# A change to a kernel

A Trainium2 kernel in Tile for eight cores. Each change is traced through the code before it is run; then its result is given, and at the end why.

## The inputs

From the reference program:

~~~python
D_MODEL = 1024
BATCH = 1
SEQ = 256
DEPTH = 2
D_MIX = D_MODEL
HEAD_DIM = 64
N_Q_HEADS = 8
N_KV_HEADS = 2
GQA_GROUP = N_Q_HEADS // N_KV_HEADS
D_ATTN = N_Q_HEADS * HEAD_DIM
D_KV = N_KV_HEADS * HEAD_DIM
WINDOW = 128
ATT_BLOCK = 128
N_BUCKETS = 32
MAX_DISTANCE = 128
D_CONV = D_MIX // 4
CONV_WIDTH = 3
D_SGU = D_MIX // 4
SGU_GROUPS = 4
SGU_GROUP_DIM = D_SGU // SGU_GROUPS
SGU_CHUNK = 128
IN_SPLITS = (D_ATTN, D_KV, D_KV, D_CONV, D_CONV, D_CONV, D_SGU, D_SGU)
D_IN = D_ATTN + 2 * D_KV + 3 * D_CONV + 2 * D_SGU
PEER_HEADS = 8
PEER_TOPK = 16
N_KEYS = 128
N_EXPERTS = N_KEYS * N_KEYS
PEER_QDIM = 256
PEER_HALF = PEER_QDIM // 2
PEER_TOKEN_BLOCK = 128
EPS = 1e-6
NEG_INF = -1e30
kernel_name = "hybrid_conv_swa_sgu_peer_adaln"
_drawn_inputs = setup_float32
def setup_float32(seed: int = 0) -> dict:
    key = jax.random.key(0)
    ks = jax.random.split(key, 20)
    f32 = jnp.float32
    nrm = lambda k, shape, s: jax.random.normal(k, shape, f32) * s
    return {
        "x": nrm(ks[0], (BATCH, SEQ, D_MODEL), 1.0),
        "c": nrm(ks[1], (BATCH, D_MODEL), 1.0),
        "rel_bias": nrm(ks[2], (N_BUCKETS, N_Q_HEADS), 0.5),
        "w_ada": nrm(ks[3], (DEPTH, D_MODEL, 6 * D_MODEL), 0.5 * D_MODEL ** -0.5),
        "b_ada": nrm(ks[4], (DEPTH, 6 * D_MODEL), 0.02),
        "norm1_g": 1.0 + nrm(ks[5], (DEPTH, D_MODEL), 0.02),
        "norm2_g": 1.0 + nrm(ks[6], (DEPTH, D_MODEL), 0.02),
        "w_in": nrm(ks[7], (DEPTH, D_MODEL, D_IN), D_MODEL ** -0.5),
        "q_norm_g": 1.0 + nrm(ks[8], (DEPTH, HEAD_DIM), 0.02),
        "k_norm_g": 1.0 + nrm(ks[9], (DEPTH, HEAD_DIM), 0.02),
        "attn_sink": nrm(ks[10], (DEPTH, N_Q_HEADS), 0.5),
        "conv_w": nrm(ks[11], (DEPTH, CONV_WIDTH, D_CONV), CONV_WIDTH ** -0.5),
        "sgu_w": nrm(ks[12], (DEPTH, SGU_GROUPS, SGU_CHUNK, SGU_CHUNK), SGU_CHUNK ** -0.5),
        "sgu_b": 1.0 + nrm(ks[13], (DEPTH, SGU_GROUPS, SGU_CHUNK), 0.02),
        "out_norm_g": 1.0 + nrm(ks[14], (DEPTH, D_MIX), 0.02),
        "w_out": nrm(ks[15], (DEPTH, D_MIX, D_MODEL), D_MIX ** -0.5),
        "peer_wq": nrm(ks[16], (DEPTH, D_MODEL, PEER_HEADS * PEER_QDIM), D_MODEL ** -0.5),
        "peer_sub_keys": nrm(ks[17], (DEPTH, PEER_HEADS, 2, N_KEYS, PEER_HALF), PEER_HALF ** -0.5),
        "peer_down": nrm(ks[18], (DEPTH, N_EXPERTS, D_MODEL), D_MODEL ** -0.5),
        "peer_up": nrm(ks[19], (DEPTH, N_EXPERTS, D_MODEL), 0.5 * PEER_HEADS ** -0.5),
    }
def setup_float32(seed=0):
    import zlib
    import numpy as np
    out = dict(_drawn_inputs(seed))
    spreads = {}
    factors = {'norm1_g': 5.384,
     'norm2_g': 8.0,
     'q_norm_g': 8.0,
     'k_norm_g': 8.0,
     'attn_sink': 8.0,
     'sgu_b': 8.0,
     'out_norm_g': 6.218}
    for name, (base, spread) in spreads.items():
        noise = np.random.default_rng([zlib.crc32(name.encode()), seed]).standard_normal(out[name].shape)
        drawn = base * np.exp(spread * noise) if base else spread * noise
        out[name] = __import__('jax').numpy.asarray(drawn.astype(out[name].dtype))
    for name, factor in factors.items():
        out[name] = (out[name] * factor).astype(out[name].dtype)
    return out
def setup_inputs():
    return {k: jnp.asarray(v).astype(jnp.bfloat16) for k, v in setup_float32(0).items()}
~~~

## The kernel

This version passes the check below. Parts that the changes do not touch are left out, as marked.

~~~python
import math
import numpy as np
import concourse.bass as bass
import concourse.tile as tile
from concourse import mybir
F32 = mybir.dt.float32
BF = mybir.dt.bfloat16
U32 = mybir.dt.uint32
A = mybir.AluOpType
AF = mybir.ActivationFunctionType
AX = mybir.AxisListType
GROUPS = [list(range(8))]
MESH = ("core_a", "core_b", "hbm")
EPS = 1e-6
NEG = -1e30
S = 256
L = 2
def input_shard_spec():
    return {
        "rel_bias": (None, MESH),
        "norm1_g": (None, MESH),
        "norm2_g": (None, MESH),
        "attn_sink": (None, MESH),
        "conv_w": (None, None, MESH),
# ... lines 25 to 32 left out
def _buckets():
    d = np.arange(128)
    r = np.log(np.maximum(d, 1).astype(np.float32) / np.float32(16)) / np.float32(math.log(128 / 16))
    large = np.minimum(16 + (r * np.float32(16)).astype(np.int32), 31)
    return np.where(d < 16, d, large)
def kernel(tc, ins, outs):
    nc = tc.nc
# ... lines 40 to 50 stand in the diff
    ind = np.zeros((128, 3), np.float32)
    ind[:64, 0] = 1.0 / 512
    ind[64:96, 1] = 1.0 / 256
    ind[96:, 2] = 1.0 / 256
    kc = np.zeros((2, 16, 16), np.float32)
    kc[0] = np.arange(16)[:, None] * 16
    kc[1] = np.arange(16)[:, None]
    cpack = np.concatenate(
        [
            np.eye(128, dtype=np.float32),
            np.full((128, 1), EPS, np.float32),
            ind,
            blk,
            np.triu(np.ones((128, 128), np.float32)),
            np.tile(kc.reshape(1, 512), (128, 1)),
# ... lines 66 to 69 left out
    code = [b for b in range(16)]
# ... lines 71 to 74 left out
    ipack = np.concatenate(
        [np.arange(128), np.arange(128), np.array(code), np.full(16, 0xF0), np.full(16, 0x0F)]
    ).astype(np.int32)
    ipack = np.tile(ipack[None, :], (128, 1))
    NIP = ipack.shape[1]
# ... lines 80 to 86 stand in the diff
        cst = st.enter_context(tc.tile_pool(name="cst", bufs=1))
        wp = st.enter_context(tc.tile_pool(name="wp", bufs=1))
        stg = st.enter_context(tc.tile_pool(name="stg", bufs=4))
        big = st.enter_context(tc.tile_pool(name="big", bufs=1))
# ... lines 91 to 101 stand in the diff
            return psb.tile([128, 512 if dt == F32 else 1024], dt, name=name, tag="b")
        tables6 = lambda: ACT.preload_act_table_set("natural_log_exp_and_others")
        tables6()
        rowsA = cst.tile([16, 128], BF, name="rowsA")
# ... lines 106 to 114 stand in the diff
        def load_ada(l, m):
            w = big.tile([128, 8, 128], BF, name="wada", tag=f"up{6 * l + m}")
# ... lines 117 to 125 stand in the diff
            SP.dma_start(t[:], ins["x"][0, i * 128 : i * 128 + 128, :])
            xt.append(t)
        win, wo, wq, skn, sgn, upt, dnT = {}, {}, {}, {}, {}, {}, {}
        def load_win(l):
            w = wp.tile([128, 8, 384], BF, name="win")
            src = ins["w_in"][l, :, :].rearrange("(k p) c -> p k c", p=128)
# ... lines 132 to 142 left out
            ]:
                off = SP.snap(off)
                SP.dma_start(w[:, :, o : o + n], src[:, :, bass.ds(off, n)])
            win[l] = w
        def load_wo(l):
            w = wp.tile([128, 8, 128], BF, name="wo")
# ... lines 149 to 156 left out
            w = wp.tile([128, 8, 256], BF, name="wq")
# ... lines 158 to 162 left out
        def load_experts(l):
# ... lines 164 to 175 left out
            for e in range(16):
                t = big.tile([128, 1024], BF, name="up", tag=f"up{e}")
                SP.dma_start(t[:], ins["peer_up"][l, e * 128 : (e + 1) * 128, :])
                upt[l, e] = t
        load_win(0)
        ident = cp[:, 0:128]
        epsc = cp[:, 128:129]
        indc = cp[:, 129:132]
        blkm = cp[:, 132:260]
        triu = cp[:, 260:388]
        ACT.dma_start(cp[:, 129:NCP], d_cpack[:, 129:NCP])
        ip = cst.tile([128, NIP], mybir.dt.int32, name="ip")
        ACT.dma_start(ip[:], d_ipack[:, :])
        idx7 = ip[:, 0:256]
        codes = ip[:, 256 : 256 + NCD]
        abmask = ip[:, 256 + NCD : 256 + NCD + 32]
        identb = cst.tile([128, 128], BF, name="identb")
        V.tensor_copy(identb[:], ident)
# ... lines 194 to 200 stand in the diff
            return v
        vecA = rows_to_cols(rowsA, 16, "vecA")
        cs = cst.tile([128, 8], F32, name="cs")
        ce = cst.tile([128, 8], F32, name="ce")
        ACT.activation(ce[:], vecA[:, 0:8], AF.Exp, scale=-1.0)
        V.tensor_scalar(ce[:], ce[:], 1.0, None, op0=A.add)
        V.reciprocal(ce[:], ce[:])
        V.tensor_mul(cs[:], vecA[:, 0:8], ce[:])
        chl = cst.tile([128, 8, 2], BF, name="chl")
        V.tensor_copy(chl[:, :, 0], cs[:])
# ... lines 211 to 217 stand in the diff
            V.tensor_add(t[:], p[:, 0:1], bvec[:, m : m + 1])
            V.tensor_add(mod[:, l, m : m + 1], p[:, 1:2], t[:])
        a1 = cst.tile([128, L], F32, name="a1")
        a2 = cst.tile([128, L], F32, name="a2")
        sa = cst.tile([128, 2], F32, name="sa")
        do_mod(0, 1, vecA[:, 8:14])
        V.scalar_tensor_tensor(sa[:, 1:2], mod[:, 0, 1:2], 1.0, vecA[:, 14:15], op0=A.add, op1=A.mult)
        do_mod(0, 0, vecA[:, 8:14])
        V.tensor_copy(sa[:, 0:1], mod[:, 0, 0:1])
        def allgather(src, dst, pattern="R p f -> S p R f"):
            with tc.collective(replica_groups=GROUPS, shared_outs=[dst], sems=1) as cc:
                inc = cc.remote_dma_broadcast_einops(dst, src, remote_sem=cc.sems[0], repeat=pattern)
                cc.wait_inc(cc.sems[0], inc, acquire=[dst])
        def alltoall(src, dst, pattern):
            with tc.collective(replica_groups=GROUPS, shared_outs=[dst], sems=1) as cc:
                inc = cc.remote_dma_broadcast_einops(dst, src, remote_sem=cc.sems[0], rearrange=pattern)
# ... lines 234 to 239 stand in the diff
            p = tbank("px", BF)
            for k in range(8):
                PE.transpose(p[:, k * 128 : k * 128 + 128], xt[i][:, k * 128 : (k + 1) * 128], identb[:])
            V.tensor_copy(xTall[:, :, i * 128 : i * 128 + 128], p[:].rearrange("p (a b) -> p a b", b=128))
            junk = big.tile([128, 1024], BF, name="junk", tag="dnT11")
            ACT.activation(junk[:], xt[i][:], AF.Square, accum_out=ssx[:, i : i + 1])
# ... lines 246 to 257 stand in the diff
            V.tensor_copy(shf[:, j, :], src)
# ... lines 259 to 264 stand in the diff
        xn = big.tile([128, 2, 128], BF, name="xn", tag="dnT15")
        SP.dma_start(xn[:], ins["x"][0, :, bass.ds(pid * 128, 128)].rearrange("(a p) d -> p a d", p=128))
        ACT.dma_start(rowsB[6:8, :], ins["norm2_g"][:, :])
        SP.dma_start(rowsB[8:10, 0:64], ins["out_norm_g"][:, bass.ds(pid * 64, 64)])
        SP.dma_start(rowsB[8:10, 64:96], ins["out_norm_g"][:, bass.ds(pid * 32 + 512, 32)])
        SP.dma_start(rowsB[8:10, 96:128], ins["out_norm_g"][:, bass.ds(pid * 32 + 768, 32)])
# ... lines 271 to 300 stand in the diff
        ong = lambda l: vecB[:, 8 + l : 9 + l]
        cwv = lambda l, j: vecB[64:96, 12 + 3 * l + j : 13 + 3 * l + j]
        gqk = cst.tile([64, L], F32, name="gqk")
        gk0 = cst.tile([64, L], F32, name="gk0")
        V.tensor_copy(gk0[:], vecB[64:128, 10:12])
        V.tensor_mul(gqk[:], vecB[0:64, 10:12], gk0[:])
        sgbf = cst.tile([1, L, 128], F32, name="sgbf")
        V.tensor_copy(sgbf[:], sgb[:])
        load_wo(0)
        load_wq(0)
# ... lines 311 to 317 stand in the diff
            t = wk.tile([128, 128], F32, name="xT")
            V.tensor_copy(t[:], px[:, i * 128 : (i + 1) * 128])
            xT.append(t)
        kcb = cst.tile([128, 2, 16, 16], BF, name="kcb")
# ... lines 322 to 330 stand in the diff
                PE.matmul(p[:, c * 128 : (c + 1) * 128], onesf[:], dg[:], start=True, stop=True)
            if scale is None:
                ACT.copy(dst, p[:, 0 : n * 128])
# ... lines 334 to 340 stand in the diff
                        p[:, 0:n], sh(k)[:, h : h + 1].broadcast_to([128, 128]), W(k),
                        start=h == 0 and k == 0, stop=h == 1 and k == 7,
                    )
            o = wk.tile([128, n], F32, name=name)
# ... lines 345 to 357 stand in the diff
            V.tensor_scalar(pay[:, 0:128], xt[:], a, None, op0=A.mult)
# ... lines 359 to 367 stand in the diff
            allgather(payf[:, 0:W], Uf[:])
            return Uf
        class Tok:
            pass
        def recv_u(Uf, name):
            o = Tok()
            o.f = Uf
            b = Uf[:].bitcast(BF)
            o.hi = b[:, :, 0:128]
            o.lo = b[:, :, 128:256]
            ss = wk.tile([128, 1], F32, name="ss" + name)
            V.tensor_reduce(ss[:], Uf[:, :, 128], axis=AX.X, op=A.add)
            o.r = wk.tile([128, 1], F32, name="r" + name)
            o.ln = wk.tile([128, 1], F32, name="ln" + name)
            ACT.activation(o.ln[:], ss[:], AF.Ln, bias=epsc, scale=1.0 / 1024)
            ACT.activation(o.r[:], o.ln[:], AF.Exp, scale=-0.5)
            return o
        def prep_proj(l):
            W = win[l]
            sh = lambda k: shl[:, l, k, :]
            o = Tok()
# ... lines 389 to 395 stand in the diff
            o.kn = wk.tile([64, S], F32, name="kn")
            o.vt = wk.tile([128, 2, 128], F32, name="vt")
# ... lines 398 to 418 stand in the diff
            qn = wk.tile([64, 128], F32, name="qn")
# ... lines 420 to 428 stand in the diff
            nm = wk.tile([128, 1], F32, name="nm")
            V.tensor_reduce(nm[:], lg[:, 0 : w + 1], axis=AX.X, op=A.max, negate=True)
# ... lines 431 to 475 stand in the diff
            cb = wk.tile([128, 128], F32, name="cb")
            cv = wk.tile([128, 128], F32, name="cv", tag="rsqk")
            ACT.copy(zc[64:96, :], xc[32:64, :])
            ACT.copy(cb[64:96, :], xc[0:32, :])
            V.tensor_mul(z[64:96, zs : zs + 128], zc[64:96, :], xc[64:96, :])
            V.tensor_scalar(cv[64:96, :], z[64:96, zs - 2 : zs + 126], cwv(l, 0), None, op0=A.mult)
            for j in (1, 2):
                V.scalar_tensor_tensor(
# ... lines 484 to 535 stand in the diff
                        pbq[:, 2 * p : 2 * p + 2], wq[l][:, k, p * 128 : p * 128 + 128], shl[:, 2 + l, k, :],
                        start=k == 0, stop=k == 7,
                    )
            bq = wk.tile([128, 2], F32, name="bq")
            V.tensor_reduce(bq[:], pbq[:, 0:4].rearrange("p (a b) -> p a b", b=2), axis=AX.X, op=A.add)
# ... lines 541 to 583 stand in the diff
            s2 = wk.tile([128, 2, 128], F32, name="s2")
            for p in range(2):
                V.max(tv[:, p, 0:8], s[:, p, :])
            for p in range(2):
# ... lines 588 to 593 stand in the diff
                V.tensor_tensor(
                    cd[:, o : o + n * m].rearrange("p (a b) -> p a b", b=m),
                    tv[:, 0, lo : lo + n].unsqueeze(2).broadcast_to([128, n, m]),
                    tv[:, 1, 0:m].unsqueeze(1).broadcast_to([128, n, m]),
                    op=A.add,
                )
                o += n * m
            V.scalar_tensor_tensor(
                cd[:].bitcast(I32), cd[:].bitcast(I32), -256, codes, op0=A.bitwise_and, op1=A.bitwise_or
            )
            bv = wk.tile([128, 16], F32, name="bv")
            cd2 = wk.tile([128, NCD], F32, name="cd2")
# ... lines 606 to 611 stand in the diff
            ACT.activation(th[:], bv[:], AF.Tanh, bias=nb[:], scale=rh[:])
            ab = wk.tile([128, 2, 16], I32, name="ab")
            V.tensor_tensor(
                ab[:], bv[:].bitcast(I32).unsqueeze(1).broadcast_to([128, 2, 16]),
                abmask.rearrange("p (a b) -> p a b", a=2), op=A.bitwise_and,
            )
            ti = wk.tile([128, 2, 16], I32, name="ti")
            V.tensor_scalar(ti[:], tv[:].bitcast(I32), 127, None, op0=A.bitwise_and)
            abf = wk.tile([128, 2, 16], BF, name="abf")
# ... lines 621 to 626 stand in the diff
            lt = wk.tile([128, 3, 16], F32, name="lt")
            V.tensor_reduce(lt[:, 0:2, :], eq[:].rearrange("p a k s -> p a s k"), axis=AX.X, op=A.add)
            de = wk.tile([128, 16], F32, name="de")
            V.tensor_scalar(de[:], th[:], -1.0, 1.0, op0=A.mult, op1=A.add)
            V.reciprocal(de[:], de[:])
            ge = wk.tile([128, 16], F32, name="ge")
            gs = wk.tile([128, 1], F32, name="gs")
            V.scalar_tensor_tensor(ge[:], th[:], 1.0, de[:], op0=A.add, op1=A.mult)
# ... lines 635 to 657 stand in the diff
                dst = Gs[:, :, c * 4 : c * 4 + 4]
                if c % 2 == 0:
                    ACT.copy(dst, pg[:].rearrange("p (t i) -> p i t", t=4))
                else:
# ... lines 662 to 671 stand in the diff
            for k in range(8):
                ACT.activation(h2[:, k, :], ht[:, k, :], AF.Identity, bias=shf[:, 2 + l, k : k + 1])
            at = wk.tile([128, 16, 128], BF, name="at")
            for q in range(4):
                pa = bbank("pa")
                for e in range(4):
                    for k in range(8):
                        PE.matmul(
# ... lines 680 to 684 left out
        def expert_out(l, i, at, GA, x2):
            WT = wk.tile([128, 16, 128], BF, name="WT", tag="J")
            for h in range(2):
                V.tensor_tensor(
                    WT[:, 8 * h : 8 * h + 8, :].rearrange("p i (r t) -> p i r t", t=16),
                    GA[:, :, 128 * h : 128 * h + 128].rearrange("p r (i t) -> p i r t", t=16),
                    at[:, 8 * h : 8 * h + 8, :].rearrange("p i (r t) -> p i r t", t=16),
                    op=A.mult,
                )
            pt = wk.tile([128, 8, 128], BF, name="pt", tag="Gs")
            for hb in range(2):
                pu = bbank("pu")
                for d in range(4):
                    db = hb * 4 + d
                    for e in range(16):
                        PE.matmul(
# ... lines 701 to 703 left out
                if hb == 0:
                    ACT.copy(pt[:, 0:4, :], pu[:].rearrange("p (a b) -> p a b", a=4))
                else:
                    V.tensor_copy(pt[:, 4:6, :], pu[:, 0:256].rearrange("p (a b) -> p a b", a=2))
# ... lines 708 to 714 stand in the diff
            V.scalar_tensor_tensor(x3[:], pr_[:, 0:128], mod[:, l, 5:6], x2[:], op0=A.mult, op1=A.add)
            return x3
        U = []
        for i in range(2):
            o = Tok()
            o.hi = U0[:, :, 0, i * 128 : i * 128 + 128]
            o.lo = U0[:, :, 1, i * 128 : i * 128 + 128]
# ... lines 722 to 731 stand in the diff
                for m in range(6):
# ... lines 733 to 771 stand in the diff
~~~

## The check

Each version is built for the chip and then run in the instruction-level simulator with its race detector on. The run must end, and the outputs must be finite and agree with the reference within bounds. A version can fail by a data race, a semaphore race, a deadlock, NaN or inf, wrong values, a read of memory that it has not written, or a refusal by the build. The simulator fills memory that was never written with NaN and refuses most reads of bytes that still belong to an earlier tile. Tile gives a tile its slot at its first write; tiles of one tag take their slots in the order in which the code first writes them, while other ready work may be reordered; a deadlock over slots is found when the kernel is built.

## Change 1, to the kernel above

~~~diff
--- before.py
+++ after.py
@@ -40,11 +40,11 @@
     V, ACT, PE, PO, SP = nc.vector, nc.scalar, nc.tensor, nc.gpsimd, nc.sync
     out = outs[0]
     bk = _buckets()
-    oh = np.zeros((32, 384), np.float32)
-    ermask = np.full((1, 384), NEG, np.float32)
+    oh = np.zeros((33, 384), np.float32)
+    oh[32, :] = NEG
     for xx in range(128, 256):
         oh[bk[255 - xx], xx] = 1.0
-        ermask[0, xx] = 0.0
+        oh[32, xx] = 0.0
     blk = np.zeros((128, 128), np.float32)
     blk[:64, :64] = 1.0 / 64
     blk[64:, 64:] = 1.0 / 64
@@ -80,7 +80,6 @@
     d_cpack = nc.inline_tensor(cpack, name="cpack")
     d_ipack = nc.inline_tensor(ipack, name="ipack")
     d_oh = nc.inline_tensor(oh, name="ohb")
-    d_erm = nc.inline_tensor(ermask, name="ermask")
     d_ext = nc.dram_tensor("er_scratch", [128, 384], F32)
     from contextlib import ExitStack
     with ExitStack() as st:
@@ -91,11 +90,13 @@
         rcv = st.enter_context(tc.tile_pool(name="rcv", bufs=2))
         wk = st.enter_context(tc.tile_pool(name="wk", bufs=2))
         w1 = st.enter_context(tc.tile_pool(name="w1", bufs=1))
-        pss = st.enter_context(tc.tile_pool(name="pss", bufs=4, space=bass.MemoryType.PSUM))
+        pss = st.enter_context(tc.tile_pool(name="pss", bufs=1, space=bass.MemoryType.PSUM))
         pst = st.enter_context(tc.tile_pool(name="pst", bufs=2, space=bass.MemoryType.PSUM))
         psb = st.enter_context(tc.tile_pool(name="psb", bufs=2, space=bass.MemoryType.PSUM))
-        def bank(name, dt=F32):
-            return pss.tile([128, 512 if dt == F32 else 1024], dt, name=name, tag="s")
+        def mbank(i, name):
+            return pss.tile([128, 512], F32, name=name, tag=f"m{i}")
+        def sbank(i, name, dt=F32):
+            return pss.tile([128, 512 if dt == F32 else 1024], dt, name=name, tag=f"s{i}")
         def tbank(name, dt=F32):
             return pst.tile([128, 512 if dt == F32 else 1024], dt, name=name, tag="t")
         def bbank(name, dt=F32):
@@ -106,9 +107,8 @@
         rowsB = cst.tile([18, 128], BF, name="rowsB")
         cp = cst.tile([128, NCP], F32, name="cp")
         V.memset(rowsB[:], 0.0)
-        ACT.dma_start(rowsA[0:8, :], ins["c"][0, :].rearrange("(a b) -> a b", b=128))
-        ACT.dma_start(cp[:, 0:129], d_cpack[:, 0:129])
-        ACT.dma_start(rowsA[14:16, :], ins["norm1_g"][:, :])
+        ohs = big.tile([33, 384], F32, name="ohs", tag="dnT12")
+        rb = cst.tile([32, 1], BF, name="rb")
         pid = SP.partition_id()
         src_b = lambda l: ins["b_ada"][l, :].rearrange("(m d) -> m d", m=6)[:, bass.ds(pid * 128, 128)]
         wada = {}
@@ -117,9 +117,14 @@
             src = ins["w_ada"][l, :, :].rearrange("(k p) (m d) -> m p k d", p=128, m=6)
             SP.dma_start(w[:], src[m][:, :, bass.ds(pid * 128, 128)])
             wada[l, m] = w
+        ACT.dma_start(rowsA[0:8, :], ins["c"][0, :].rearrange("(a b) -> a b", b=128))
+        ACT.dma_start(rowsA[14:16, :], ins["norm1_g"][:, :])
+        ACT.dma_start(cp[:, 0:129], d_cpack[:, 0:129])
+        ACT.dma_start(rb[:], ins["rel_bias"][:, :])
+        ACT.dma_start(ohs[:], d_oh[:, :])
+        SP.dma_start(rowsA[8:14, :], src_b(0))
         load_ada(0, 1)
         load_ada(0, 0)
-        SP.dma_start(rowsA[8:14, :], src_b(0))
         xt = []
         for i in range(2):
             t = big.tile([128, 1024], BF, name="xt", tag=f"up{12 + i}")
@@ -194,7 +199,7 @@
         onesf = cst.tile([128, 128], F32, name="onesf")
         V.memset(onesf[:], 1.0)
         def rows_to_cols(rows, n, name):
-            p = bank("pr", BF)
+            p = tbank("pr", BF)
             PE.transpose(p[:, 0:n], rows[:, :], identb[0:n, 0:n])
             v = cst.tile([128, n], F32, name=name)
             V.tensor_copy(v[:], p[:, 0:n])
@@ -211,7 +216,7 @@
         V.tensor_sub(chl[:, :, 1], cs[:], chl[:, :, 0])
         mod = cst.tile([128, L, 6], F32, name="mod")
         def do_mod(l, m, bvec):
-            p = bank("pmod")
+            p = tbank("pmod")
             for k in range(8):
                 PE.matmul(p[:, 0:2], wada[l, m][:, k, :], chl[:, k, :], start=k == 0, stop=k == 7)
             t = wk.tile([128, 1], F32, name="modt")
@@ -234,6 +239,18 @@
                 cc.wait_inc(cc.sems[0], inc, acquire=[dst])
         SA = cst.tile([128, 8, 2], F32, name="SA")
         allgather(sa[:], SA[:])
+        rbf = cst.tile([32, 1], F32, name="rbf")
+        V.tensor_copy(rbf[:], rb[:])
+        rbb = w1.tile([33, 128], F32, name="rbb")
+        V.tensor_scalar(rbb[0:32, :], onesf[0:32, :], rbf[:], None, op0=A.mult)
+        V.memset(rbb[32:33, :], 1.0)
+        pe_ = tbank("pext")
+        PE.matmul(pe_[:, 0:384], rbb[:], ohs[:], start=True, stop=True)
+        ext = big.tile([128, 384], F32, name="ext", tag="dnT14")
+        V.tensor_copy(ext[:], pe_[:, 0:384])
+        SP.dma_start(d_ext[:, :], ext[:])
+        biasT = cst.tile([128, 256], F32, name="biasT")
+        SP.dma_start(biasT[:], bass.AP(d_ext, 127, [[383, 128], [1, 256]]))
         xTall = w1.tile([128, 8, S], BF, name="xTall")
         ssx = cst.tile([128, 2], F32, name="ssx")
         for i in range(2):
@@ -246,12 +263,6 @@
         def rstd(o, i, scale):
             ACT.activation(o, i, AF.Ln, bias=epsc[: o.shape[0]], scale=scale)
             ACT.activation(o, o, AF.Exp, scale=-0.5)
-        U0 = w1.tile([128, 8, 2, S], BF, name="U0")
-        for k in range(8):
-            ACT.activation(U0[:, k, 0, :], xTall[:, k, :], AF.Copy, scale=SA[:, k, 1:2])
-            V.scalar_tensor_tensor(
-                U0[:, k, 1, :], xTall[:, k, :], SA[:, k, 1:2], U0[:, k, 0, :], op0=A.mult, op1=A.subtract
-            )
         shf = cst.tile([128, 4, 8], F32, name="shf")
         shl = cst.tile([128, 4, 8, 2], BF, name="shl")
         def set_shift(j, src):
@@ -259,6 +270,12 @@
             V.tensor_copy(shl[:, j, :, 0], shf[:, j, :])
             V.tensor_sub(shl[:, j, :, 1], shf[:, j, :], shl[:, j, :, 0])
         set_shift(0, SA[:, :, 0])
+        U0 = w1.tile([128, 8, 2, S], BF, name="U0")
+        for k in range(8):
+            ACT.activation(U0[:, k, 0, :], xTall[:, k, :], AF.Copy, scale=SA[:, k, 1:2])
+            last_lo = V.scalar_tensor_tensor(
+                U0[:, k, 1, :], xTall[:, k, :], SA[:, k, 1:2], U0[:, k, 0, :], op0=A.mult, op1=A.subtract
+            )
         for l in range(L):
             load_ada(0, 2 + 2 * l)
             load_ada(0, 3 + 2 * l)
@@ -271,30 +288,11 @@
         SP.dma_start(rowsB[0:6, :], src_b(1))
         ACT.dma_start(rowsB[10:12, 0:64], ins["q_norm_g"][:, :])
         ACT.dma_start(rowsB[10:12, 64:128], ins["k_norm_g"][:, :])
-        for l in range(L):
-            ACT.dma_start(rowsB[12 + 3 * l : 15 + 3 * l, 64:96], ins["conv_w"][l, :, :])
+        ACT.dma_start(rowsB[12:18, 64:96], ins["conv_w"].rearrange("l j c -> (l j) c"))
         sinkb = cst.tile([128, L], BF, name="sinkb")
-        for l in range(L):
-            ACT.dma_start(sinkb[:, l : l + 1], ins["attn_sink"][l : l + 1, :].broadcast_to([128, 1]))
+        ACT.dma_start(sinkb[:], ins["attn_sink"].rearrange("l o -> o l").broadcast_to([128, L]))
         sgb = cst.tile([1, L, 128], BF, name="sgb")
         ACT.dma_start(sgb[:], ins["sgu_b"][:, 0, :].unsqueeze(0))
-        ohs = big.tile([32, 384], F32, name="ohs", tag="dnT12")
-        ACT.dma_start(ohs[:], d_oh[:, :])
-        erm = big.tile([128, 384], F32, name="erm", tag="dnT13")
-        ACT.dma_start(erm[:], d_erm[0:1, :].broadcast_to([128, 384]))
-        rb = cst.tile([32, 1], BF, name="rb")
-        ACT.dma_start(rb[:], ins["rel_bias"][:, :])
-        rbf = cst.tile([32, 1], F32, name="rbf")
-        V.tensor_copy(rbf[:], rb[:])
-        rbb = w1.tile([32, 128], F32, name="rbb")
-        V.tensor_scalar(rbb[:], onesf[0:32, :], rbf[:], None, op0=A.mult)
-        pe_ = bank("pext")
-        PE.matmul(pe_[:, 0:384], rbb[:], ohs[:], start=True, stop=True)
-        ext = big.tile([128, 384], F32, name="ext", tag="dnT14")
-        V.tensor_add(ext[:], pe_[:, 0:384], erm[:])
-        SP.dma_start(d_ext[:, :], ext[:])
-        biasT = cst.tile([128, 256], F32, name="biasT")
-        SP.dma_start(biasT[:], bass.AP(d_ext, 127, [[383, 128], [1, 256]]))
         vecB = rows_to_cols(rowsB, 18, "vecB")
         n1 = lambda l: vecA[:, 14 + l : 15 + l]
         n2 = lambda l: vecB[:, 6 + l : 7 + l]
@@ -311,7 +309,7 @@
         for m in range(2, 6):
             do_mod(0, m, vecA[:, 8:14])
         V.scalar_tensor_tensor(a2[:, 0:1], mod[:, 0, 4:5], 1.0, n2(0), op0=A.add, op1=A.mult)
-        px = bank("pxo", BF)
+        px = tbank("pxo", BF)
         xT = []
         for i in range(2):
             PE.transpose(px[:, i * 128 : (i + 1) * 128], xn[:, i, :], identb[:])
@@ -322,9 +320,8 @@
         V.tensor_copy(kcb[:].rearrange("p a b c -> p (a b c)"), cp[:, 388:900])
         iotaJ = cst.tile([128, 128, 16], BF, name="iotaJ")
         PO.iota(iotaJ[:], [[1, 128], [0, 16]], base=0, channel_multiplier=0, allow_small_or_imprecise_dtypes=True)
-        def bcast(r, dst, scale=None):
+        def bcast(p, r, dst, scale=None):
             n = r.shape[1]
-            p = bank("pbc")
             for c in range(n):
                 dg = wk.tile([128, 128], F32, name="dg")
                 V.tensor_scalar(dg[:], ident, r[:, c : c + 1], None, op0=A.mult)
@@ -334,7 +331,7 @@
             else:
                 ACT.activation(dst, p[:, 0 : n * 128], AF.Copy, scale=scale)
         def row_bias(W, sh, n, name):
-            p = bank("prow")
+            p = tbank("prow")
             for h in range(2):
                 for k in range(8):
                     PE.matmul(
@@ -345,13 +342,13 @@
             ACT.copy(o[:], p[:, 0:n])
             return o
         def col_bias(W, sh, name):
-            p = bank("pcol")
+            p = tbank("pcol")
             for k in range(8):
                 PE.matmul(p[:, 0:2], W(k), sh(k), start=k == 0, stop=k == 7)
             o = wk.tile([128, 1], F32, name=name)
             V.tensor_reduce(o[:], p[:, 0:2], axis=AX.X, op=A.add)
             return o
-        def send_u(xt, a, extras=()):
+        def send_u(p, xt, a, extras=()):
             W = 129 + len(extras)
             payf = wk.tile([128, 131], F32, name="upay")
             pay = payf[:].bitcast(BF)
@@ -359,9 +356,8 @@
             V.scalar_tensor_tensor(pay[:, 128:256], xt[:], a, pay[:, 0:128], op0=A.mult, op1=A.subtract)
             sq = wk.tile([128, 128], F32, name="xsq", tag="q0")
             ACT.activation(sq[:], xt[:], AF.Square)
-            p = bank("pss")
-            PE.matmul(p[:, 0:1], sq[:], onesf[:, 0:1], start=True, stop=True)
-            V.tensor_copy(payf[:, 128:129], p[:, 0:1])
+            PE.matmul(p, sq[:], onesf[:, 0:1], start=True, stop=True)
+            V.tensor_copy(payf[:, 128:129], p)
             for j, e in enumerate(extras):
                 V.tensor_copy(payf[:, 129 + j : 130 + j], e)
             Uf = rcv.tile([128, 8, W], F32, name="U")
@@ -389,7 +385,7 @@
             o.bA = col_bias(lambda k: W[:, k, 0:128], sh, "bA")
             o.bB = row_bias(lambda k: W[:, k, 128:256], sh, 128, "bB")
             o.bC = col_bias(lambda k: W[:, k, 256:384], sh, "bC")
-            pw = bank("pw", BF)
+            pw = tbank("pw", BF)
             PE.transpose(pw[:, 0:128], sgn[l][:], identb[:])
             o.wsT = wk.tile([128, 128], F32, name="wsT")
             V.tensor_mul(o.wsT[:], pw[:, 0:128], triu)
@@ -398,21 +394,26 @@
             o.z = wk.tile([128, S + 2], F32, name="z")
             V.memset(o.z[64:96, 0:2], 0.0)
             return o
-        def mixers(l, i, u, pj, extras=()):
+        def mixers(l, i, u, pj, res):
             W = win[l]
             ts = slice(i * 128, i * 128 + 128)
-            pA = bank("pA")
+            m = mbank(i, "mx")
+            pA, pB, pC, pX = (m[:, j * 128 : j * 128 + 128] for j in range(4))
             for h, src in enumerate((u.hi, u.lo)):
                 for k in range(8):
-                    PE.matmul(pA[:, 0:128], W[:, k, 0:128], src[:, k, :], start=h == 0 and k == 0, stop=h == 1 and k == 7)
+                    PE.matmul(pA, W[:, k, 0:128], src[:, k, :], start=h == 0 and k == 0, stop=h == 1 and k == 7)
             rbc = wk.tile([128, 128], F32, name="rbc")
-            bcast(u.r, rbc[:])
+            bcast(pX, u.r, rbc[:])
             x1 = wk.tile([128, 128], F32, name="x1")
-            V.tensor_mul(x1[:], pA[:, 0:128], rbc[:])
+            V.tensor_mul(x1[:], pA, rbc[:])
             sq = wk.tile([128, 128], F32, name="sqk")
             ACT.activation(sq[:], x1[:], AF.Square, bias=pj.bA[:])
-            pn = bank("pn")
+            yield
+            pn = sbank(i, "pn")
             PE.matmul(pn[:, 0:128], blkm, sq[:], start=True, stop=True)
+            for h, src in enumerate((u.hi, u.lo)):
+                for k in range(8):
+                    PE.matmul(pB, src[:, k, :], W[:, k, 128:256], start=h == 0 and k == 0, stop=h == 1 and k == 7)
             rs = wk.tile([128, 128], F32, name="rsqk")
             rstd(rs[:], pn[:, 0:128], 1.0)
             q0 = wk.tile([64, 128], F32, name="q0")
@@ -420,9 +421,13 @@
             V.scalar_tensor_tensor(q0[:], x1[0:64], pj.bA[0:64], rs[0:64], op0=A.add, op1=A.mult)
             ACT.activation(qn[:], q0[:], AF.Copy, scale=gqk[:, l : l + 1])
             V.scalar_tensor_tensor(pj.kn[:, ts], x1[64:128], pj.bA[64:128], rs[64:128], op0=A.add, op1=A.mult)
+            yield
             w = 128 * (i + 1)
-            pL = bank("pL")
+            pL = sbank(i, "pL")
             PE.matmul(pL[:, 0:w], qn[:], pj.kn[:, 0:w], start=True, stop=True)
+            for h, src in enumerate((u.hi, u.lo)):
+                for k in range(8):
+                    PE.matmul(pC, W[:, k, 256:384], src[:, k, :], start=h == 0 and k == 0, stop=h == 1 and k == 7)
             lg = wk.tile([128, 257], F32, name="lg")
             V.tensor_copy(lg[:, w : w + 1], sinkb[:, l : l + 1])
             V.scalar_tensor_tensor(lg[:, 0:w], pL[:, 0:w], 0.125, biasT[:, 256 - w : 256], op0=A.mult, op1=A.add)
@@ -431,45 +436,38 @@
             pp = wk.tile([128, 257], F32, name="pp")
             sm = wk.tile([128, 1], F32, name="sm")
             ACT.activation(pp[:, 0 : w + 1], lg[:, 0 : w + 1], AF.Exp, bias=nm[:], accum_out=sm[:])
-            V.reciprocal(sm[:], sm[:])
-            pq = wk.tile([128, 256], F32, name="pq", tag="lg")
-            V.tensor_scalar(pq[:, 0:w], pp[:, 0:w], sm[:], None, op0=A.mult)
-            pB = bank("pB")
-            for h, src in enumerate((u.hi, u.lo)):
-                for k in range(8):
-                    PE.matmul(pB[:, 0:128], src[:, k, :], W[:, k, 128:256], start=h == 0 and k == 0, stop=h == 1 and k == 7)
+            yield
             vt = pj.vt
-            V.scalar_tensor_tensor(vt[:, i, :], pB[:, 0:128], u.r[:], pj.bB[:], op0=A.mult, op1=A.add)
-            pT = bank("pT")
-            for j in range(i + 1):
-                PE.transpose(pT[:, j * 128 : j * 128 + 128], pq[:, j * 128 : j * 128 + 128], ident)
-            pTs = wk.tile([128, 256], F32, name="pTs", tag="pp")
-            V.tensor_copy(pTs[:, 0:w], pT[:, 0:w])
-            Y = wk.tile([128, 128], F32, name="Y")
-            py = bank("py")
-            for j in range(i + 1):
-                PE.matmul(py[0:64, 0:128], vt[:, j, 0:64], pTs[:, j * 128 : j * 128 + 128], start=j == 0, stop=j == i)
-            V.tensor_copy(Y[0:64, :], py[0:64, 0:128])
-            pC = bank("pC")
-            for h, src in enumerate((u.hi, u.lo)):
-                for k in range(8):
-                    PE.matmul(pC[:, 0:128], W[:, k, 256:384], src[:, k, :], start=h == 0 and k == 0, stop=h == 1 and k == 7)
-            x1c = wk.tile([128, 128], F32, name="x1c", tag="x1")
-            V.tensor_mul(x1c[:], pC[:, 0:128], rbc[:])
-            xc = wk.tile([128, 128], F32, name="xc")
-            ACT.activation(xc[:], x1c[:], AF.Identity, bias=pj.bC[:])
+            V.scalar_tensor_tensor(vt[:, i, :], pB, u.r[:], pj.bB[:], op0=A.mult, op1=A.add)
             bst = wk.tile([128, 6], F32, name="bst")
             mv = wk.tile([128, 2], F32, name="mv")
             V.bn_stats(bst[:], vt[:, i, 64:128])
             V.bn_aggr(mv[:], bst[:])
             rv = wk.tile([128, 1], F32, name="rv")
             rstd(rv[:], mv[:, 1:2], 1.0)
+            V.reciprocal(sm[:], sm[:])
+            pq = wk.tile([128, 256], F32, name="pq", tag="lg")
+            V.tensor_scalar(pq[:, 0:w], pp[:, 0:w], sm[:], None, op0=A.mult)
+            yield
+            pT = sbank(i, "pT")
+            for j in range(i + 1):
+                PE.transpose(pT[:, j * 128 : j * 128 + 128], pq[:, j * 128 : j * 128 + 128], ident)
             vn = wk.tile([128, 32], F32, name="vn")
             V.tensor_scalar(vn[:], vt[:, i, 64:96], mv[:, 0:1], rv[:], op0=A.subtract, op1=A.mult)
-            pm = bank("pm")
-            PE.matmul(pm[0:32, 0:128], vn[:], pj.wsT[:], start=True, stop=False)
-            PE.matmul(pm[0:32, 0:128], onesf[0:1, 0:32], sgbf[:, l, :], start=False, stop=True)
-            V.tensor_mul(Y[96:128, :], pm[0:32, 0:128], xc[96:128, :])
+            pm = pX[0:32, :]
+            PE.matmul(pm, vn[:], pj.wsT[:], start=True, stop=False)
+            PE.matmul(pm, onesf[0:1, 0:32], sgbf[:, l, :], start=False, stop=True)
+            pTs = wk.tile([128, 256], F32, name="pTs", tag="pp")
+            V.tensor_copy(pTs[:, 0:w], pT[:, 0:w])
+            yield
+            Y = wk.tile([128, 128], F32, name="Y")
+            py = sbank(i, "py")
+            for j in range(i + 1):
+                PE.matmul(py[0:64, 0:128], vt[:, j, 0:64], pTs[:, j * 128 : j * 128 + 128], start=j == 0, stop=j == i)
+            x1c = wk.tile([128, 128], F32, name="x1c", tag="x1")
+            V.tensor_mul(x1c[:], pC, rbc[:])
+            xc = wk.tile([128, 128], F32, name="xc")
+            ACT.activation(xc[:], x1c[:], AF.Identity, bias=pj.bC[:])
             z = pj.z
             zs = 2 + i * 128
             zc = wk.tile([128, 128], F32, name="zc")
@@ -484,52 +482,60 @@
                     cv[64:96, :], z[64:96, zs - 2 + j : zs + 126 + j], cwv(l, j), cv[64:96, :], op0=A.mult, op1=A.add
                 )
             V.tensor_mul(Y[64:96, :], cv[64:96, :], cb[64:96, :])
+            V.tensor_mul(Y[96:128, :], pm, xc[96:128, :])
+            V.tensor_copy(Y[0:64, :], py[0:64, 0:128])
+            yield
             ypf = wk.tile([128, 132], F32, name="yp")
             yp = ypf[:].bitcast(BF)
             V.tensor_scalar(yp[:, 0:128], Y[:], ong(l), None, op0=A.mult)
-            V.scalar_tensor_tensor(yp[:, 128:256], Y[:], ong(l), yp[:, 0:128], op0=A.mult, op1=A.subtract)
             ysq = wk.tile([128, 128], F32, name="ysq", tag="sqk")
             ACT.activation(ysq[:], Y[:], AF.Square)
-            pys = bank("pys")
-            PE.matmul(pys[:, 0:3], ysq[:], indc, start=True, stop=True)
-            V.tensor_copy(ypf[:, 128:131], pys[:, 0:3])
+            V.scalar_tensor_tensor(yp[:, 128:256], Y[:], ong(l), yp[:, 0:128], op0=A.mult, op1=A.subtract)
+            PE.matmul(pA[:, 0:3], ysq[:], indc, start=True, stop=True)
+            V.tensor_copy(ypf[:, 128:131], pA[:, 0:3])
+            res[i] = ypf
+        def send_y(ypf, extras=()):
             for j, e in enumerate(extras):
                 V.tensor_copy(ypf[:, 131 + j : 132 + j], e)
-            YA = rcv.tile([128, 8, 131 + len(extras)], F32, name="YA", tag="U")
+            YA = rcv.tile([128, 8, 131 + len(extras)], F32, name="YA", tag="GA")
             allgather(ypf[:, 0 : 131 + len(extras)], YA[:])
             return YA
-        def out_proj(l, i, YAf, xres, extras=()):
+        def out_proj(l, i, YAf, xres, res, extras=()):
             YA = YAf[:].bitcast(BF)
-            po = [bank(f"po{q}") for q in range(3)]
+            m = mbank(i, "po")
+            po = [m[:, j * 128 : j * 128 + 128] for j in range(3)]
             rows = [(0, 64), (64, 96), (96, 128)]
-            for c in range(8):
-                for h in range(2):
-                    for q, (lo, hi) in enumerate(rows):
+            for q, (lo, hi) in enumerate(rows):
+                for c in range(8):
+                    for h in range(2):
                         PE.matmul(
-                            po[q][:, 0:128], wo[l][lo:hi, c, :], YA[lo:hi, c, h * 128 : h * 128 + 128],
+                            po[q], wo[l][lo:hi, c, :], YA[lo:hi, c, h * 128 : h * 128 + 128],
                             start=c == 0 and h == 0, stop=c == 7 and h == 1,
                         )
             ys = wk.tile([128, 3], F32, name="ys")
             V.tensor_reduce(ys[:], YAf[:, :, 128:131].rearrange("p r k -> p k r"), axis=AX.X, op=A.add)
             rstd(ys[:], ys[:], 1.0)
-            rsb = w1.tile([128, 384], F32, name="rsb")
-            bcast(ys, rsb[:], mod[:, l, 2:3])
+            yield
+            rsb = wk.tile([128, 384], F32, name="rsb")
+            bcast(sbank(i, "prs"), ys, rsb[:], mod[:, l, 2:3])
+            yield
             x2 = wk.tile([128, 128], F32, name="x2")
             t = [wk.tile([128, 128], F32, name=f"t{q}", tag=("xc", "zc", "cb")[q]) for q in range(3)]
             for q in range(3):
-                V.tensor_mul(t[q][:], po[q][:, 0:128], rsb[:, q * 128 : q * 128 + 128])
+                V.tensor_mul(t[q][:], po[q], rsb[:, q * 128 : q * 128 + 128])
             V.tensor_add(t[0][:], t[0][:], xres[:])
             V.tensor_add(t[1][:], t[1][:], t[2][:])
             V.tensor_add(x2[:], t[0][:], t[1][:])
-            return x2, send_u(x2, a2[:, l : l + 1], extras)
+            yield
+            res[i] = (x2, send_u(m[:, 384:385], x2, a2[:, l : l + 1], extras))
         def prep_peer(l):
             o = Tok()
-            pk = bank("pk", BF)
+            pk = tbank("pk", BF)
             for p in range(2):
                 PE.transpose(pk[:, p * 128 : p * 128 + 128], skn[l][:, p, :], identb[:])
             o.skT = wk.tile([128, 2, 128], BF, name="skT")
             V.tensor_copy(o.skT[:].rearrange("p a b -> p (a b)"), pk[:, 0:256])
-            pbq = bank("pbq")
+            pbq = tbank("pbq")
             for p in range(2):
                 for k in range(8):
                     PE.matmul(
@@ -541,43 +547,46 @@
             bqh = wk.tile([128, 2, 2], BF, name="bqh")
             V.tensor_copy(bqh[:, :, 0], bq[:])
             V.tensor_sub(bqh[:, :, 1], bq[:], bqh[:, :, 0])
-            pbs = bank("pbs")
+            pbs = tbank("pbs")
             for p in range(2):
                 PE.matmul(pbs[0:2, p * 128 : p * 128 + 128], bqh[:, p, :], o.skT[:, p, :], start=True, stop=True)
             o.bs = wk.tile([2, 256], F32, name="bs")
             V.tensor_copy(o.bs[:], pbs[0:2, 0:256])
             return o
-        def route(l, i, u, pp_):
+        def route(l, i, u, pp_, res):
             I32 = mybir.dt.int32
             ri = wk.tile([128, 1], F32, name="ri")
             ACT.activation(ri[:], u.ln[:], AF.Exp, scale=0.5)
             rh = wk.tile([128, 1], F32, name="rh")
             V.tensor_scalar(rh[:], u.r[:], 0.5, None, op0=A.mult)
-            pri = bank("pri")
+            m = mbank(i, "mr")
+            pri = sbank(i, "pri")
             PE.matmul(pri[0:2, 0:128], ri[:].broadcast_to([128, 2]), ident, start=True, stop=True)
             rir = wk.tile([2, 128], F32, name="rir", tag="qn")
             V.tensor_copy(rir[:], pri[0:2, 0:128])
+            yield
             qhi = wk.tile([128, 2, 128], BF, name="qhi")
             qlo = wk.tile([128, 2, 128], BF, name="qlo")
-            pS = bank("pS")
+            pS = m[:, 256:512]
             for p in range(2):
-                pQ = bank("pQ")
+                pQ = m[:, p * 128 : p * 128 + 128]
                 for h, src in enumerate((u.hi, u.lo)):
                     for k in range(8):
                         PE.matmul(
-                            pQ[:, 0:128], wq[l][:, k, p * 128 : p * 128 + 128], src[:, k, :],
+                            pQ, wq[l][:, k, p * 128 : p * 128 + 128], src[:, k, :],
                             start=h == 0 and k == 0, stop=h == 1 and k == 7,
                         )
-                ACT.copy(qhi[:, p, :], pQ[:, 0:128])
-                V.tensor_sub(qlo[:, p, :], pQ[:, 0:128], qhi[:, p, :])
+                ACT.copy(qhi[:, p, :], pQ)
+                V.tensor_sub(qlo[:, p, :], pQ, qhi[:, p, :])
             for p in range(2):
                 ps_ = pS[:, p * 128 : p * 128 + 128]
                 PE.matmul(ps_, rir[:], pp_.bs[:, p * 128 : p * 128 + 128], start=True, stop=False)
                 PE.matmul(ps_, qhi[:, p, :], pp_.skT[:, p, :], start=False, stop=False)
                 PE.matmul(ps_, qlo[:, p, :], pp_.skT[:, p, :], start=False, stop=True)
+            yield
             s = wk.tile([128, 2, 128], F32, name="s")
             V.scalar_tensor_tensor(
-                s[:].rearrange("p a b -> p (a b)").bitcast(I32), pS[:, 0:256].bitcast(I32), -128, idx7,
+                s[:].rearrange("p a b -> p (a b)").bitcast(I32), pS.bitcast(I32), -128, idx7,
                 op0=A.bitwise_and, op1=A.bitwise_or,
             )
             tv = wk.tile([128, 2, 16], F32, name="tv")
@@ -588,6 +597,7 @@
                 V.match_replace(s2[:, p, :], tv[:, p, 0:8], s[:, p, :], -3e38)
             for p in range(2):
                 V.max(tv[:, p, 8:16], s2[:, p, :])
+            yield
             cd = wk.tile([128, NCD], F32, name="cd")
             o = 0
             for lo, n, m in [(0, 1, 16), (1, 3, 8), (4, 4, 3), (8, 8, 1)]:
@@ -606,6 +616,7 @@
             V.max(bv[:, 0:8], cd[:])
             V.match_replace(cd2[:], bv[:, 0:8], cd[:], -3e38)
             V.max(bv[:, 8:16], cd2[:])
+            yield
             nb = wk.tile([128, 1], F32, name="nb")
             V.scalar_tensor_tensor(nb[:], bv[:, 0:1], -1.0, rh[:], op0=A.mult, op1=A.mult)
             th = wk.tile([128, 16], F32, name="th")
@@ -621,6 +632,7 @@
             V.tensor_copy(abf[:], ab[:])
             tif = wk.tile([128, 2, 16], BF, name="tif")
             V.tensor_copy(tif[:], ti[:])
+            yield
             eq = wk.tile([128, 2, 16, 16], BF, name="eq", tag="s2")
             V.tensor_tensor(eq[:], abf[:].unsqueeze(2).broadcast_to([128, 2, 16, 16]), kcb[:], op=A.is_equal)
             V.tensor_tensor(eq[:], eq[:], tif[:].unsqueeze(3).broadcast_to([128, 2, 16, 16]), op=A.mult)
@@ -635,23 +647,26 @@
             V.tensor_reduce(gs[:], ge[:], axis=AX.X, op=A.add)
             V.reciprocal(gs[:], gs[:])
             V.tensor_scalar(lt[:, 2, :], ge[:], gs[:], None, op0=A.mult)
-            pl = bank("pl")
+            yield
+            pl = sbank(i, "pl")
             for c in range(3):
                 PE.transpose(pl[0:16, c * 128 : c * 128 + 128], lt[:, c, :], ident)
             lp = wk.tile([16, 3, 128], BF, name="lp")
             V.tensor_copy(lp[:], pl[0:16, 0:384].rearrange("p (a b) -> p a b", a=3))
             LA = rcv.tile([128, 3, 16], BF, name="LA")
             alltoall(lp[:], LA[:], "R k c (S f) -> S (R k) c f")
-            return LA
-        def gate_matrix(l, i, LA):
+            res[i] = LA
+        def gate_matrix(l, i, LA, res):
             J = wk.tile([128, 128, 16], BF, name="J")
             I1 = w1.tile([128, 128, 16], BF, name="I1", tag="xTall")
             bc = lambda c: LA[:, c, :].unsqueeze(1).broadcast_to([128, 128, 16])
             V.tensor_tensor(J[:], bc(1), iotaJ[:], op=A.is_equal)
             V.tensor_tensor(I1[:], bc(0), iotaJ[:], op=A.is_equal)
             V.tensor_tensor(I1[:], I1[:], bc(2), op=A.mult)
+            yield
             Gs = wk.tile([128, 128, 16], BF, name="Gs")
             for c in range(4):
+                yield
                 pg = tbank("pg")
                 for t in range(4):
                     PE.matmul(pg[:, t * 128 : t * 128 + 128], J[:, :, c * 4 + t], I1[:, :, c * 4 + t], start=True, stop=True)
@@ -662,10 +677,10 @@
                     V.tensor_copy(dst, pg[:].rearrange("p (t i) -> p i t", t=4))
             GA = rcv.tile([128, 8, 256], BF, name="GA")
             alltoall(Gs[:].rearrange("p i t -> p (i t)"), GA[:], "R p (S f) -> S p R f")
-            return GA
+            res[i] = GA
         def acts(l, i, u):
             r2bc = wk.tile([128, 128], F32, name="r2bc", tag="rbc")
-            bcast(u.r, r2bc[:])
+            bcast(sbank(i, "pb2")[:, 0:128], u.r, r2bc[:])
             ht = w1.tile([128, 8, 128], F32, name="ht", tag="U0")
             V.tensor_tensor(ht[:], u.hi, r2bc[:].unsqueeze(1).broadcast_to([128, 8, 128]), op=A.mult)
             h2 = wk.tile([128, 8, 128], BF, name="h2")
@@ -708,7 +723,7 @@
                     ACT.copy(pt[:, 6:8, :], pu[:, 256:512].rearrange("p (a b) -> p a b", a=2))
             RA = rcv.tile([128, 8, 128], BF, name="RA")
             alltoall(pt[:], RA[:], "R p S f -> S p R f")
-            pr_ = bank("pred")
+            pr_ = sbank(i, "pred")
             for c in range(8):
                 PE.matmul(pr_[:, 0:128], identb[:], RA[:, c, :], start=c == 0, stop=c == 7)
             x3 = wk.tile([128, 128], F32, name="xT")
@@ -722,10 +737,20 @@
             o.r = cst.tile([128, 1], F32, name=f"r0{i}")
             rstd(o.r[:], ssx[:, i : i + 1], 1.0 / 1024)
             U.append(o)
+        def lockstep(*gens):
+            gens = list(gens)
+            while gens:
+                for g in list(gens):
+                    try:
+                        next(g)
+                    except StopIteration:
+                        gens.remove(g)
         pj = prep_proj(0)
         for l in range(L):
-            YA = [mixers(l, i, U[i], pj, [mod[:, 0, 3:4]] if l == 0 and i == 0 else []) for i in range(2)]
             if l == 0:
+                yp = {}
+                lockstep(*(mixers(0, i, U[i], pj, yp) for i in range(2)))
+                YA = [send_y(yp[0], [mod[:, 0, 3:4]]), send_y(yp[1])]
                 set_shift(2, YA[0][:, :, 131])
                 for m in range(6):
                     load_ada(1, m)
@@ -733,39 +758,51 @@
                     do_mod(1, m, vecB[:, 0:6])
                 V.scalar_tensor_tensor(a1[:, 1:2], mod[:, 1, 1:2], 1.0, n1(1), op0=A.add, op1=A.mult)
                 V.scalar_tensor_tensor(a2[:, 1:2], mod[:, 1, 4:5], 1.0, n2(1), op0=A.add, op1=A.mult)
-            x2, U2f = [], []
-            for i in range(2):
-                a, b = out_proj(l, i, YA[i], xT[i], [mod[:, 1, 0:1], mod[:, 1, 3:4]] if l == 0 and i == 1 else [])
-                x2.append(a)
-                U2f.append(b)
+            o = {}
+            lockstep(
+                *(
+                    out_proj(l, i, YA[i], xT[i], o, [mod[:, 1, 0:1], mod[:, 1, 3:4]] if l == 0 and i == 1 else [])
+                    for i in range(2)
+                )
+            )
+            x2, U2f = [o[0][0], o[1][0]], [o[0][1], o[1][1]]
             if l == 0:
                 set_shift(1, U2f[1][:, :, 129])
                 set_shift(3, U2f[1][:, :, 130])
+            pe = prep_peer(l)
             load_experts(l)
             if l == 0:
                 load_win(1)
                 load_wo(1)
                 load_wq(1)
-            pe = prep_peer(l)
             U2 = [recv_u(U2f[i], f"b{i}") for i in range(2)]
-            LA = [route(l, i, U2[i], pe) for i in range(2)]
-            GA = [gate_matrix(l, i, LA[i]) for i in range(2)]
+            LA, GA = {}, {}
+            lockstep(*(route(l, i, U2[i], pe, LA) for i in range(2)))
+            for i in range(2):
+                lockstep(gate_matrix(l, i, LA[i], GA))
             at = [acts(l, i, U2[i]) for i in range(2)]
             if l == 0:
                 pj = prep_proj(1)
-            xT, Uf = [], []
+            xT = []
+            yp = {}
+            YA = []
             for i in range(2):
                 x3 = expert_out(l, i, at[i], GA[i], x2[i])
                 xT.append(x3)
                 if l == 0:
-                    Uf.append(send_u(x3, a1[:, 1:2]))
+                    Uf = send_u(sbank(i, "pss")[:, 0:1], x3, a1[:, 1:2])
+                    if i == 1:
+                        YA.append(send_y(yp[0]))
+                    u = recv_u(Uf, f"a{i}")
+                    for _ in mixers(1, i, u, pj, yp):
+                        pass
+                    if i == 1:
+                        YA.append(send_y(yp[1]))
                 else:
-                    pf = bank("pf")
+                    pf = sbank(i, "pf")
                     PE.transpose(pf[:, 0:128], x3[:], ident)
                     ob = wk.tile([128, 128], BF, name="ob")
                     V.tensor_copy(ob[:], pf[:, 0:128])
-                    OA = rcv.tile([128, 8, 128], BF, name="OA", tag="RA")
+                    OA = rcv.tile([128, 8, 128], BF, name="OA", tag="U")
                     allgather(ob[:], OA[:])
                     SP.dma_start(out[0, i * 128 : i * 128 + 128, :], OA[:].rearrange("p r d -> p (r d)"))
-            if l == 0:
-                U = [recv_u(Uf[i], f"a{i}") for i in range(2)]
~~~

### Trace

**1. Hunks in order.**
- `oh` becomes [33,384]; row 32 carries the mask. `ermask` and `d_erm` go.
- `pss` goes from one tag of 4 to tags `m0`, `m1`, `s0`, `s1` with bufs=1.
- `ohs` (tag `dnT12`), `rb` and several ACT loads move earlier.
- `rows_to_cols`, `do_mod` and the biases move to tag `t`.
- The bias table block moves up and uses K=33. `U0` moves after `set_shift(0, ...)`.
- The `conv_w` and `attn_sink` loads become one DMA each.
- `bcast` and `send_u` take their PSUM operand from the caller.
- `mixers`, `out_proj`, `route` and `gate_matrix` become generators; `send_y` is split off.
- `mixers`, `out_proj` and `route` pack several groups into one bank `m`.
- `YA` takes tag `GA`, `OA` takes tag `U`, and `rsb` moves from `w1` to `wk`.
- The layer loop uses `lockstep`; layer 1 mixers run between the two `expert_out` calls.

**2. PSUM count.** Four tags of one bank in `pss`, two banks in `pst` and two in `psb` make 8. A BF tile of 1024 and an F32 tile of 512 are both 2 KiB. The eight banks of the partition are exactly filled.

**3. Bias table.** Are all 33 rows of `rbb` written? `rbb[0:32, :]` comes from `V.tensor_scalar` and `V.memset(rbb[32:33, :], 1.0)` gives the last, starting at partition 32. For column 200, row 32 of `oh` is 0 and the one-hot row gives the bias. For column 10 the product is 1.0 × -1e30, which is finite. The `biasT` read ends at 127 + 383·127 + 255 = 49023, below 128·384 = 49152. The values stand.

**4. Merged DMAs.** The `conv_w` shard is (2,3,32), so `(l j) c` is (6,32) and fits `rowsB[12:18, 64:96]`; old row 12 + 3l + j is kept. The `attn_sink` shard is (2,1), becomes (1,2) and broadcasts to [128,2]. `rowsB` was cleared by `V.memset(rowsB[:], 0.0)`. `rb` and `ohs` are loaded before `rbf` and the matmul read them.

**5. Accumulation groups in `mixers`.** Does a `start` in one quarter of the bank break another group? By the Trainium skill's PSUM page, a first matmul clears written bits over the whole bank in its quadrants, and leaves the data. The code order in bank `m0` is the 16 matmuls of pA, one for pX, 16 of pB, 16 of pC, two of pm, then one into `pA[:, 0:3]`. No group is open when the next begins. The other generator writes `m1`. Reads by V and ACT of one quarter while PE writes another lie in one tile, where Tile orders different engines by bank. The packing of full-height matmuls holds.

**6. `route`.** `pQ` for p=0 fills columns 0–127, for p=1 128–255, and `pS` 256–511. Each `pS` group is three matmuls in a row, and p=1 starts after p=0 has its stop. `pri` and `pl` share `s{i}` one after the other, `pri` being read into `rir` before `pl` is written. No open group is cut.

**7. `out_proj`.** The old code used `po = [bank(f"po{q}") for q in range(3)]`, three banks. The new one uses `po = [m[:, j * 128 : j * 128 + 128] for j in range(3)]`, one bank. The operands are `wo[l][lo:hi, c, :]` and `YA[lo:hi, c, ...]` with rows (0,64), (64,96), (96,128). Thus q=0 contracts on array rows 0–63, q=1 on 64–95 and q=2 on 96–127: different row tiles.

Each writes all 128 partitions, so all four quadrants of that bank, 128 fp32 columns each. The first trip is q=0, c=0, h=0 into columns 0–127; trip 16 is q=0, c=7, h=1. Trip 17 is q=1, c=0, h=0 into columns 128–255, and trip 33 is q=2, c=0, h=0 into 256–383.

Does anything hold trip 33 until trip 32 has left the array? Trip 32 runs on rows 64–95 and trip 33 on rows 96–127, both 32 rows high. No data passes between them: columns 128–255 against 256–383, and `wo` and `YA` are only read. Both are on PE, so only queue order stands between them. The skill's TensorE page says matmuls on distinct row groups run concurrently, starting about 4 ns apart, and end in order; order of end is not separation of their writes.

The PSUM page says that different row tiles may not access one bank at the same time, that software must synchronise them, and that such writes collide at four or more fp32 columns. Tile's bank ordering covers pairs of different engines; for two TensorE instructions it leaves queue order, which does not suffice across row tiles. Making q the outer loop reduces the crossings to trips 16/17 and 32/33, but leaves those two.

**8. Is the pair closed elsewhere?** The reads of `po[q]` come only after a `yield`, from V. `ys` and `rstd` touch SBUF. The `yield` of `lockstep` orders tracing only. Between trips 32 and 33 nothing in the code of this generator is issued, and `YA` has arrived whole before either. Matmuls of the other chunk could be scheduled in between, but no line makes that so. The pair stays unordered.

**9. Other mixed heights.** `pm` has K=128 followed by K=1 at row 0, and `ps_` K=2 followed by K=128. The full-height matmul occupies the rows of the short one, so those are not disjoint row tiles. `out_proj` is the only such place.

**10. Slots.** Tag `GA` is written as YA0, YA1, GA0, GA1, then in the last loop of layer 0 YA0, YA1, and in layer 1 GA0, GA1. The third pair needs GA0 and GA1 free: `expert_out(0)` reads GA0 before `send_y(yp[0])`, and `expert_out(1)` reads GA1 before `send_y(yp[1])`. Tag `U` has U2f0, U2f1, Uf0, Uf1, U2f0, U2f1, OA0, OA1; `acts` and `mixers` are each issued before the reuse. In `wk`, in the lockstep of layer 0 `pq` takes the slot of `lg` after the Exp reads it, and `pTs` that of `pp` after `pq`. `s{i}` runs pn, pL, pT, py, each read before the next. No cycle appears.

**11. Order in lockstep.** For i=1, `pL` reads `pj.kn[:, 0:256]`; chunk 0 writes its half one segment earlier. `py` reads `vt[:, 0]` written two segments earlier. `z` at zs - 2 = 128 reads columns 128–129, written by chunk 0 first in the same segment. All exist.

**12. Space.** `rsb` grows by 1536 bytes and tag `GA` from 4096 to 4224 bytes per slot, while `U` shrinks slightly. The total cannot be formed from the printed lines.

**13. Weighing.** Values, slots and groups trace cleanly. The one fault is the three row tiles of `out_proj` in one PSUM bank, met at the first `out_proj` of layer 0 with no wait at its two crossings. The forecast is a PSUM bank conflict reported as a race; the doubt is whether the simulator counts two matmuls of one queue as concurrent.

Verdict before the run: it fails with a data race (chance of passing: 32 in 100).

### Result

The version failed with a data race.

~~~text
concourse.bass_interp.WorkerRaceCondition: Worker process crashed during simulation: 1 (exit code 1), 2 (exit code 1), 3 (exit code 1), 4 (exit code 1), 5 (exit code 1), 6 (exit code 1), 7 (exit code 1), 8 (exit code 1)
Worker 1 raised bass_rust.PsumBankConflict: PSUM bank conflict (core 0): PE WRITE(po_778) and the earlier PE WRITE(po_778) both use PSUM bank 0, partitions 0-31, and nothing orders them: the earlier instruction is PE instruction #577 and engine PE is only synchronized with PE instructions through #493. PSUM collision: two Tensor Engine matmuls from different row tiles (stationary operands at SBUF partitions 64 and 96, tiling mode 32x128) write the same PSUM bank quadrant (partitions 0-127 and 0-127) without ordering. The PE array runs different row tiles of one tiling mode concurrently; on trn [cut]
Prior Instruction I-810 :  PE Matmult out=[dt.float32@po_778_set+128:[[512, 128], [1, 128]]] in=[dt.bfloat16@YA_679_set+137144:[[2112, 32], [1, 128]], dt.bfloat16@wo_305_set+66432:[[1024, 32], [1, 128]]] start_tensor_calc=False stop_tensor_calc=True tile_size=(32, 128) tile_position=(64, 0) ldweights=False  layer=timed_kernel
Current Instruction I-811 :  PE Matmult out=[dt.float32@po_778_set+256:[[512, 128], [1, 128]]] in=[dt.bfloat16@YA_679_set+202752:[[2112, 32], [1, 128]], dt.bfloat16@wo_305_set+98304:[[1024, 32], [1, 128]]] start_tensor_calc=True stop_tensor_calc=False tile_size=(32, 128) tile_position=(96, 0) ldweights=False  layer=timed_kernel
Prior Instruction Traceback:
File "kernel.py", line 762, in kernel
lockstep(
File "kernel.py", line 745, in lockstep
next(g)
File "kernel.py", line 511, in out_proj
PE.matmul(
~~~

## Trying a fix

Step 7 found it: I-810 writes po_778+128 from SBUF partition 64 and I-811 po_778+256 from 96, its trips 32 and 33, both in bank 0; the message is cut after that. The patch gives each row group its own bank; tags `t` and `b` have idle ones here.

~~~diff
--- before.py
+++ after.py
@@ -504,5 +504,5 @@
             YA = YAf[:].bitcast(BF)
             m = mbank(i, "po")
-            po = [m[:, j * 128 : j * 128 + 128] for j in range(3)]
+            po = [m[:, 0:128], tbank("po1")[:, 0:128], bbank("po2")[:, 0:128]]
             rows = [(0, 64), (64, 96), (96, 128)]
             for q, (lo, hi) in enumerate(rows):
~~~

The three row groups of a chunk now write three live tiles, hence three banks, so both crossings close. Two chunks hold both slots of `t` and of `b`; `prs` keeps `s{i}`, so the reads that free them depend on no further `t` or `b` slot, and PSUM stays at eight banks. No SBUF is added. The remaining doubt is slot trouble when the patched version is built, or a race or wrong values after the first `out_proj`, which the stopped run never reached. Chance of passing: 84 in 100.

The patched version passed the check.

The run confirms that the three separate banks remove the reported conflict, and that the slots of `t` and `b` suffice; the patched version was not run on a chip. The patch cures the fault and adds no synchronization among the matmuls of a chunk. It gives up the packing of `out_proj` into one bank and holds all four `t` and `b` slots until V has read the groups, so `prep_peer`'s `pk` waits for a `t` slot.

## Why change 1 failed

By the Trainium skill's PSUM page, matmuls from different row tiles of one tiling mode may not write one bank quadrant unordered, and disjoint columns do not help. Before the change, three `bank(f"po{q}")` tiles, all live at once, kept the groups in three banks, even with `q` as the innermost loop.

A run of the failing version on a chip would be harmed too: that page measured error 1004 at four or more fp32 columns, and these matmuls write 128.

The trace in hindsight. Step 7 decided it, and the trips 32 and 33 that it names are the reported pair. Step 1 says that several ACT loads move earlier; only those of `rb` and `ohs` do, while the three ACT loads into `rowsA` and `cp` move down, and the load that moves up into `rowsA` is one of SP. The last line of step 1 fits chunk 0 alone, since the layer 1 `mixers` of chunk 1 come after the second `expert_out`. Step 7's "leaves those two" goes beyond the result: trip 16 is 64 rows high and trip 17 is 32, two tiling modes, and the failing run passed that crossing without a report. The message and the page's measurement speak of one tiling mode, so only 32/33 is shown.

The result settles the doubt of step 13: the detector does count two matmuls of one queue as concurrent when they lie on different row tiles of one tiling mode. Step 12 left its sum open for unprinted lines; the version did build. The patched version passed, so the check found no second fault behind the first.

To carry over. When matmul groups are merged into one PSUM bank, compare the start partition and height of their stationary operands: groups of one tiling mode on disjoint rows that write the same quadrants need separate banks or a synchronization between them, even on one queue and in disjoint columns.
